# A change to a kernel

A Trainium2 kernel in raw Bass. Each change is traced through the code before it is run; then its result is given, and at the end why.

## The inputs

From the reference program:

~~~python
D_MODEL = 1024
BATCH = 1
SEQ = 1024
DEPTH = 1
CHUNK = 64
HEAD_DIM = 64
NORM_EPS = 1e-6
SB_HEADS = 4
SB_BLOCK = 128
SWA_HEADS = 4
SWA_KV_HEADS = 2
SWA_GROUP = SWA_HEADS // SWA_KV_HEADS
SWA_WINDOW = 128
SWA_WINDOW_CHUNKS = SWA_WINDOW // CHUNK
GLA_HEADS = 4
GLA_DK = 64
GLA_DV = 128
GLA_GATE_RANK = 16
GLA_GATE_TAU = 16.0
SB_W = SB_HEADS * HEAD_DIM
SWA_QW = SWA_HEADS * HEAD_DIM
SWA_KVW = SWA_KV_HEADS * HEAD_DIM
GLA_KW = GLA_HEADS * GLA_DK
GLA_VW = GLA_HEADS * GLA_DV
MIX_W = SB_W + SWA_QW + GLA_VW
IN_SPLITS = (SB_W, SB_W, SB_W, SWA_QW, SWA_KVW, SWA_KVW, GLA_KW, GLA_KW, GLA_VW, GLA_VW, GLA_GATE_RANK)
IN_W = sum(IN_SPLITS)
PEER_HEADS = 8
PEER_KEYS = 128
PEER_EXPERTS = PEER_KEYS * PEER_KEYS
PEER_DQ = 256
PEER_TOPK = 16
PEER_TOKEN_BLOCK = 128
kernel_name = "hybrid_sb_swa_gla_peer_trunk"
F32 = jnp.float32
_drawn_inputs = setup_inputs
def setup_inputs(seed: int = 0) -> dict:
    key = jax.random.key(seed)
    ks = jax.random.split(key, 20)
    n = jax.random.normal
    L, D = DEPTH, D_MODEL
    return {
        "x": n(ks[0], (BATCH, SEQ, D), F32),
        "c": n(ks[1], (BATCH, D), F32),
        "w_ada": n(ks[2], (L, D, 6 * D), F32) * (0.3 * D ** -0.5),
        "b_ada": n(ks[3], (L, 6 * D), F32) * 0.01,
        "g_norm_mix": 1.0 + 0.02 * n(ks[4], (L, D), F32),
        "w_in": n(ks[5], (L, D, IN_W), F32) * D ** -0.5,
        "g_q": 1.0 + 0.02 * n(ks[6], (L, HEAD_DIM), F32),
        "g_k": 1.0 + 0.02 * n(ks[7], (L, HEAD_DIM), F32),
        "sinks": 0.5 * n(ks[8], (L, SWA_HEADS), F32),
        "w_gla_a": n(ks[9], (L, GLA_GATE_RANK, GLA_KW), F32) * GLA_GATE_RANK ** -0.5,
        "b_gla_a": 0.01 * n(ks[10], (L, GLA_KW), F32),
        "g_mix_out": 1.0 + 0.02 * n(ks[11], (L, MIX_W), F32),
        "w_out": n(ks[12], (L, MIX_W, D), F32) * MIX_W ** -0.5,
        "g_norm_ffn": 1.0 + 0.02 * n(ks[13], (L, D), F32),
        "w_peer_q": n(ks[14], (L, D, PEER_HEADS * PEER_DQ), F32) * D ** -0.5,
        "peer_keys": n(ks[15], (L, 2, PEER_KEYS, PEER_DQ // 2), F32) * (PEER_DQ // 2) ** -0.5,
        "peer_u": n(ks[16], (L, PEER_EXPERTS, D), F32) * D ** -0.5,
        "peer_v": n(ks[17], (L, PEER_EXPERTS, D), F32),
    }
def setup_inputs(seed=0):
    import zlib
    import numpy as np
    out = dict(_drawn_inputs(seed))
    spreads = {}
    factors = {'b_ada': 3.414,
     'g_norm_mix': 6.988,
     'g_q': 8.0,
     'g_k': 8.0,
     'sinks': 8.0,
     'w_gla_a': 3.623,
     'b_gla_a': 64.0,
     'g_mix_out': 21.594,
     'g_norm_ffn': 26.198}
    for name, (base, spread) in spreads.items():
        noise = np.random.default_rng([zlib.crc32(name.encode()), seed]).standard_normal(out[name].shape)
        drawn = base * np.exp(spread * noise) if base else spread * noise
        out[name] = __import__('jax').numpy.asarray(drawn.astype(out[name].dtype))
    for name, factor in factors.items():
        out[name] = (out[name] * factor).astype(out[name].dtype)
    return out
~~~

## The kernel

This version passes the check below. Parts that the changes do not touch are left out, as marked.

~~~python
from contextlib import ExitStack
import numpy as np
import concourse.bass as bass
from concourse import mybir
F32 = mybir.dt.float32
F32R = mybir.dt.float32r
BF16 = mybir.dt.bfloat16
U32 = mybir.dt.uint32
ALU = mybir.AluOpType
ACT = mybir.ActivationFunctionType
AX = mybir.AxisListType
LINE = 512
P = 128
T = 1024
NT = T // P
D = 1024
KD = D // P
HALF = 512
EPS = 1e-6
HD = 64
H = 4
DV = 128
CHUNK = 64
NC = T // CHUNK
RANK = 16
TAU = 16.0
PH = 8
KEYS = 128
TOPK = 16
NEG = -1.0e30
SOFT_LINEAR = 30.0
NFM = 8
TMW = 256
NTM = 7
TM_SBV, TM_SWQ, TM_SWK, TM_SWV, TM_GV, TM_GG = 0, 256, 512, 640, 768, 1280
QKG = 6
SWA_ORDER = (0, 2, 1, 3)
NA = 4
NB_TILES = NT - NA
TA = NA * P
TBD = NB_TILES * P
PICKS = P * NA
class Steps:
    def __init__(self, eng, sem):
        self.eng, self.sem, self.n = eng, sem, 0
    def link(self, ins):
        self.n += 1
        ins.then_inc(self.sem, 1)
# ... lines 49 to 57 stand in the diff
        name=nc.get_next_instruction_name(), engine=mybir.EngineType.Activation, ins=[], outs=[],
        act_func_set_id=EXP_AND_LN))
def allocators(nc, ctx):
    def sb(name, shape, dt=F32):
        return ctx.enter_context(nc.sbuf_tensor(name, shape, dt, align_bytes=LINE if dt is F32R else 32))
    def ps(name, shape, dt=F32):
        return ctx.enter_context(nc.psum_tensor(name, shape, dt))
    def sem(name):
        TAKEN.append(nc.alloc_semaphore(name))
        return TAKEN[-1]
    return sb, ps, sem
class Norm:
    def __init__(self, nc, ctx, k, src, which, hi, lo, tag):
        sb, ps, sem = allocators(nc, ctx)
        self.nc, self.k, self.src, self.which, self.hi, self.lo = nc, k, src, which, hi, lo
        self.x = sb(tag + "x", [P, 4, D])
        self.square = sb(tag + "square", [P, D])
        self.ssq = sb(tag + "ssq", [P, NT])
        self.std = sb(tag + "std", [P, NT])
        self.rstd = sb(tag + "rstd", [P, NT])
        self.eps = sb(tag + "eps", [P, 1])
        self.xn = sb(tag + "xn", [P, 2, D])
        self.full = sb(tag + "full", [P, 2, KD, P])
        self.turned = ps(tag + "turned", [P, 2, KD, P])
        self.x_in = [sem(tag + f"x_in{b}") for b in range(4)]
        (self.ssq_ready, self.std_ready, self.rstd_ready, self.normed, self.turned_ready, self.full_ready,
         self.hi_ready, self.lo_ready, self.eps_ready) = map(
            sem, [tag + n for n in ("ssq_ready", "std_ready", "rstd_ready", "normed", "turned_ready", "full_ready",
                                    "hi_ready", "lo_ready", "eps_ready")])
    def columns(self, parts, n):
        per = NT // len(parts)
        return parts[n // per][:, :, n % per * P:(n % per + 1) * P]
    def load(self, sp, n):
        if n >= 4:
            sp.wait_ge(self.normed, n - 3)
        sp.dma_start(self.x[:, n % 4], self.src[n * P:(n + 1) * P, :]).then_inc(self.x_in[n % 4], 16)
    def deviation(self, act, n):
        act.wait_ge(self.x_in[n % 4], 16 * (n // 4 + 1))
        if n == 0:
            act.wait_ge(self.eps_ready, 1)
        self.nc.scalar.activation(self.square[:], self.x[:, n % 4], ACT.Square,
                                  accum_out=self.ssq[:, n:n + 1]).then_inc(self.ssq_ready, 1)
        act.wait_ge(self.ssq_ready, n + 1)
        self.nc.scalar.activation(self.std[:, n:n + 1], self.ssq[:, n:n + 1], ACT.Sqrt, bias=self.eps[:, 0:1],
                                  scale=1.0 / D).then_inc(self.std_ready, 1)
    def split_high(self, act, n):
        act.wait_ge(self.full_ready, n + 1)
        self.nc.scalar.activation(self.columns(self.hi, n), self.full[:, n % 2], ACT.Copy).then_inc(self.hi_ready, 1)
    def prepare(self, dve):
        self.nc.vector.memset(self.eps[:], EPS).then_inc(self.eps_ready, 1)
    def normalise(self, dve, n):
        dve.wait_ge(self.std_ready, n + 1)
        dve.wait_ge(self.x_in[n % 4], 16 * (n // 4 + 1))
# ... lines 111 to 125 left out
    def split_low(self, pool, n):
        pool.wait_ge(self.hi_ready, n + 1)
        self.nc.gpsimd.tensor_tensor(self.columns(self.lo, n), self.full[:, n % 2],
                                     self.columns(self.hi, n).bitcast(F32), ALU.subtract).then_inc(self.lo_ready, 1)
# ... lines 130 to 151 left out
    def on_gpsimd(self, pool):
        for n in range(NT):
            self.split_low(pool, n)
# ... lines 155 to 253 left out
def project_in(nc, k, d, hi, lo, fm, tm, wide_row):
    with ExitStack() as ctx:
# ... lines 256 to 325 left out
        with nc.Block(no_gpsimd_drain=True) as block:
# ... lines 327 to 382 left out
            def _(dve):
# ... lines 384 to 398 left out
                def take(i):
# ... lines 400 to 403 left out
                    if m in (2, 5):
                        gate = (k.gate1, k.gate2)[which][:, at]
                        nc.vector.tensor_tensor(gate, gate, row, ALU.subtract).then_inc(row_taken, 1)
                    elif m == 3:
                        nc.vector.tensor_tensor(k.shift[:, which, js], k.b_col[:, m, js], row[:, 0:HJ],
                                                ALU.subtract).then_inc(row_taken, 1)
                    else:
                        s.link(nc.vector.tensor_tensor(column[:], k.b_col[:, m, js], row[:, 0:HJ], ALU.subtract))
# ... lines 412 to 435 left out
                for n, (kind, j, wide) in enumerate(jobs):
# ... lines 437 to 440 left out
                    nc.vector.tensor_tensor(wlo[:, 0:KD * wide], raw[:, n % 2, 0:KD * wide],
                                            whi[:, n % 2, 0:KD * wide].bitcast(F32), ALU.subtract).then_inc(lo_ready, 1)
# ... lines 443 to 458 left out
            def _(pe):
# ... lines 460 to 481 left out
                for n, (kind, j, wide) in enumerate(jobs):
# ... lines 483 to 489 left out
                    if kind == "pair":
                        wh = whi[:, n % 2].rearrange("p (j k c) -> p k j c", j=2, c=TMW)
                        wl = wlo[:].rearrange("p (j k c) -> p k j c", j=2, c=TMW)
                        low_half, last_half = KD // 2 * (j % 2), j % 2 == 1
                        for i, t in enumerate(turns):
# ... lines 495 to 502 left out
                            for kk in range(KD // 2):
                                for a in (hi, lo):
                                    nc.tensor.matmul(bank(t), a[:, low_half + kk, at], wh[:, kk],
                                                     start=not last_half and kk == 0 and a is hi, stop=False)
                        pe.wait_ge(lo_ready, n + 1)
                        for i, t in enumerate(turns):
                            at = slice(t * P, (t + 1) * P)
                            for kk in range(KD // 2):
                                mm = nc.tensor.matmul(bank(t), hi[:, low_half + kk, at], wl[:, kk], start=False,
# ... lines 512 to 762 left out
def sliding_window(nc, k, d, tm, o):
    W2 = 2 * P
    with ExitStack() as ctx:
# ... lines 766 to 770 left out
        top = sb("sw_top", [P, 2, H])
# ... lines 772 to 792 left out
        with nc.Block(no_gpsimd_drain=True) as block:
# ... lines 794 to 828 left out
            def _(dve):
# ... lines 830 to 842 left out
                for m in range(NT):
# ... lines 844 to 849 left out
                    nc.vector.tensor_reduce(top[:, b], logit[:, b, :, cols(m)], AX.X, ALU.max).then_inc(raw_taken, 1)
# ... lines 851 to 853 left out
                    s.link(nc.vector.scalar_tensor_tensor(below[:, b], top[:, b], -1.0, less_sinks[:], ALU.mult, ALU.min))
# ... lines 855 to 1061 left out
class Clear:
    PIECES = 8
    def __init__(self, nc, ctx, scratch):
# ... lines 1065 to 1067 left out
        self.zero_ready, self.cleared = sem("clear_zero_ready"), sem("clear_cleared")
    def zero(self, pool):
        self.nc.gpsimd.memset(self.zeros[:], 0.0).then_inc(self.zero_ready, 1)
    def part(self, sp, which):
        each = KEYS // (2 * self.PIECES)
        sp.wait_ge(self.zero_ready, 1)
        for piece in range(which * self.PIECES, (which + 1) * self.PIECES):
            dst = self.scratch[piece * each:(piece + 1) * each].rearrange("a i t -> i a t")
            sp.dma_start(dst, self.zeros[:].unsqueeze(1).to_broadcast([P, each, TBD])).then_inc(self.cleared, 16)
    def done(self, sp):
        sp.wait_ge(self.cleared, 16 * 2 * self.PIECES)
class OutWeights:
    def __init__(self, d, first, arrived):
        self.d, self.first, self.arrived = d, first, arrived
# ... lines 1082 to 1084 left out
def project_out_and_norm(nc, k, d, o, w_out, x1, his, los, load_ahead):
    with ExitStack() as ctx:
        sb, ps, sem = allocators(nc, ctx)
        SLOTS = 3
        PIECES = 4
        KQ = KD // PIECES
        hi = sb("po_hi", [P, 2, KD, P], F32R)
        lo = sb("po_lo", [P, 2, KD, P], F32R)
        second, second_low = split_in_place(nc, ctx, "po_w_second", [P, KD, HALF])
        raw, wlo = (w_out.first[0], second), (w_out.first[1], second_low)
        whi = sb("po_whi", [P, 2, KD, HALF], F32R)
        x = sb("po_x", [P, SLOTS, D])
        ssq, std, rstd = (sb("po_" + n, [P, NT]) for n in ("ssq", "std", "rstd"))
        eps = sb("po_eps", [P, 1])
        turned = ps("po_turned", [P, 2, KD, P])
        y = ps("po_y", [P, 2, HALF])
        turned2 = ps("po_turned2", [P, KD, P])
        x_in = [sem(f"po_x_in{b}") for b in range(SLOTS)]
        turned_ready, hi_ready, lo_ready, whi_ready, wlo_ready, y_ready, gated_ready, x1_ready, stored, \
            ssq_ready, std_ready, rstd_ready, normed, turned2_ready, full_ready, hi2_ready, lo2_ready, eps_ready \
            = map(sem, ("po_turned_ready", "po_hi_ready", "po_lo_ready", "po_whi_ready", "po_wlo_ready", "po_y_ready",
                        "po_gated_ready", "po_x1_ready", "po_stored", "n2_ssq_ready", "n2_std_ready", "n2_rstd_ready",
                        "n2_normed", "n2_turned_ready", "n2_full_ready", "n2_hi_ready", "n2_lo_ready", "n2_eps_ready"))
        units = [(s, 2 * p + b) for p in range(NT // 2) for s in range(2) for b in range(2)]
        ends = [units.index((1, t)) for t in range(NT)]
        def rows(a, t):
            return a[t * P:(t + 1) * P, :]
        def columns(parts, t):
            return parts[t // NA][:, :, t % NA * P:(t % NA + 1) * P]
        def slot(t):
            return x[:, t % SLOTS]
        def blocks(t):
            return x[:, t % SLOTS].rearrange("p (k c) -> p k c", k=KD)
        with nc.Block(no_gpsimd_drain=True) as block:
            @block.sync
            def _(sp):
                w_out.load(sp, 1, raw[1])
                for t in range(NT):
                    if t >= SLOTS:
                        sp.wait_ge(lo2_ready, t - SLOTS + 1)
                    sp.dma_start(slot(t), rows(d["x"], t)).then_inc(x_in[t % SLOTS], 16)
                load_ahead(sp)
            @block.gpsimd
            def _(pool):
                def store(t):
                    pool.wait_ge(x1_ready, ends[t] + 1)
                    pool.dma_start(rows(x1, t), o[:, t]).then_inc(stored, 16)
                def split_low(t):
                    pool.wait_ge(hi2_ready, t + 1)
                    nc.gpsimd.tensor_tensor(columns(los, t), blocks(t), columns(his, t).bitcast(F32),
                                            ALU.subtract).then_inc(lo2_ready, 1)
                for p in range(0, NT, 2):
# ... lines 1137 to 1143 stand in the diff
                def split_w(s, q):
                    if q == 0:
                        act.wait_ge(w_out.arrived[s], 16)
                    at = slice(q * KQ, (q + 1) * KQ)
                    nc.scalar.activation(whi[:, s, at], raw[s][:, at], ACT.Copy).then_inc(whi_ready, 1)
                def split_high(t):
                    act.wait_ge(turned_ready, t + 1)
                    if t >= 2:
                        act.wait_ge(y_ready, ends[t - 2] + 1)
                    nc.scalar.activation(hi[:, t % 2], turned[:, t % 2], ACT.Copy).then_inc(hi_ready, 1)
                def deviation(t):
                    act.wait_ge(x1_ready, ends[t] + 1)
                    nc.scalar.activation(slot(t), o[:, t], ACT.Square, accum_out=ssq[:, t:t + 1]).then_inc(ssq_ready, 1)
                    act.wait_ge(ssq_ready, t + 1)
                    nc.scalar.activation(std[:, t:t + 1], ssq[:, t:t + 1], ACT.Sqrt, bias=eps[:, 0:1],
                                         scale=1.0 / D).then_inc(std_ready, 1)
                def modulated_high(t):
                    act.wait_ge(full_ready, t + 1)
                    nc.scalar.activation(columns(his, t), blocks(t), ACT.Copy).then_inc(hi2_ready, 1)
                split_w(0, 0)
                split_high(0)
                for q in range(1, PIECES):
                    split_w(0, q)
                split_high(1)
                for q in range(PIECES):
                    split_w(1, q)
                act.wait_ge(eps_ready, 1)
                for p in range(0, NT, 2):
                    if p:
                        modulated_high(p - 2)
                        modulated_high(p - 1)
                    for t in (p, p + 1):
                        if t + 2 < NT:
                            split_high(t + 2)
                        deviation(t)
                modulated_high(NT - 2)
                modulated_high(NT - 1)
            @block.vector
            def _(dve):
                def split_w(s, q):
                    dve.wait_ge(whi_ready, PIECES * s + q + 1)
                    at = slice(q * KQ, (q + 1) * KQ)
                    nc.vector.tensor_tensor(wlo[s][:, at], raw[s][:, at], whi[:, s, at].bitcast(F32),
                                            ALU.subtract).then_inc(wlo_ready, 1)
                def split_low(t):
                    dve.wait_ge(hi_ready, t + 1)
                    if t >= 2:
                        dve.wait_ge(y_ready, ends[t - 2] + 1)
                    nc.vector.tensor_tensor(lo[:, t % 2], turned[:, t % 2], hi[:, t % 2].bitcast(F32),
                                            ALU.subtract).then_inc(lo_ready, 1)
                def residual(n):
                    s, t = units[n]
                    at = slice(s * HALF, (s + 1) * HALF)
                    dve.wait_ge(y_ready, n + 1)
                    nc.vector.tensor_tensor(o[:, t, at], y[:, n % 2], k.gate1[:, at], ALU.mult).then_inc(gated_ready, 1)
                    dve.wait_ge(gated_ready, n + 1)
                    dve.wait_ge(x_in[t % SLOTS], 16 * (t // SLOTS + 1))
                    nc.vector.tensor_tensor(o[:, t, at], o[:, t, at], x[:, t % SLOTS, at], ALU.add).then_inc(x1_ready, 1)
                def normalise(t):
                    dve.wait_ge(std_ready, t + 1)
                    nc.vector.reciprocal(rstd[:, t:t + 1], std[:, t:t + 1]).then_inc(rstd_ready, 1)
                    dve.wait_ge(rstd_ready, t + 1)
                    nc.vector.tensor_scalar(slot(t), o[:, t], rstd[:, t:t + 1], None, ALU.mult).then_inc(normed, 1)
                def modulate(t):
                    dve.wait_ge(turned2_ready, t + 1)
                    for j in range(KD):
                        last = nc.vector.tensor_scalar(blocks(t)[:, j], turned2[:, j], k.scale[:, 1, j:j + 1],
                                                       k.shift[:, 1, j:j + 1], ALU.mult, ALU.add)
                    last.then_inc(full_ready, 1)
                nc.vector.memset(eps[:], EPS).then_inc(eps_ready, 1)
                split_w(0, 0)
                split_low(0)
                for q in range(1, PIECES):
                    split_w(0, q)
                split_low(1)
                for q in range(PIECES):
                    split_w(1, q)
                for p in range(0, NT, 2):
                    for b in range(2):
                        residual(2 * p + b)
                        if p:
                            modulate(p - 2 + b)
                    for b in range(2):
                        residual(2 * p + 2 + b)
                        if p + b + 2 < NT:
                            split_low(p + b + 2)
# ... lines 1230 to 1235 stand in the diff
                    if t >= 2:
                        pe.wait_ge(lo_ready, t - 1)
                    for j in range(KD):
                        mm = nc.tensor.transpose(turned[:, t % 2, j], o[:, t, j * P:(j + 1) * P], k.ident[:])
                    mm.then_inc(turned_ready, 1)
                def turn_normed(t):
                    pe.wait_ge(normed, t + 1)
                    if t:
                        pe.wait_ge(full_ready, t)
                    for j in range(KD):
                        mm = nc.tensor.transpose(turned2[:, j], slot(t)[:, j * P:(j + 1) * P], k.ident[:])
                    mm.then_inc(turned2_ready, 1)
                turn(0)
                turn(1)
                for n, (s, t) in enumerate(units):
                    if s == 0:
                        pe.wait_ge(lo_ready, t + 1)
                    if n >= 2:
                        pe.wait_ge(gated_ready, n - 1)
                    for kk in range(KD):
                        if t == 0 and kk % KQ == 0:
                            pe.wait_ge(wlo_ready, PIECES * s + kk // KQ + 1)
                        for a, b in ((hi, whi[:, s]), (hi, wlo[s]), (lo, whi[:, s])):
                            mm = nc.tensor.matmul(y[:, n % 2], a[:, t % 2, kk], b[:, kk],
                                                  start=kk == 0 and a is hi and b is not wlo[s],
                                                  stop=kk == KD - 1 and a is lo)
                    mm.then_inc(y_ready, 1)
                    if s == 0:
                        if t + 2 < NT:
                            turn(t + 2)
                        if t >= 2:
                            turn_normed(t - 2)
                turn_normed(NT - 2)
                turn_normed(NT - 1)
PER_HEAD = 12
LEAD = 4
class Ahead:
    def __init__(self, nc, ctx, d, hi, lo, acts, tag, inputs):
        sb, ps, sem = allocators(nc, ctx)
        self.nc, self.src, self.hi, self.lo, self.acts = nc, d["peer_u"], hi, lo, acts
        self.u, self.uhi, self.ulo = inputs.u, inputs.uhi, inputs.ulo
        self.out = sb(tag + "act", [P, 2, TA])
        self.ps = ps(tag + "dots", [P, 2, TA])
        self.u_in = [sem(tag + "u_in0"), sem(tag + "u_in1")]
        self.stored = [sem(tag + "stored0"), sem(tag + "stored1")]
        self.uhi_ready, self.ulo_ready, self.dots_ready, self.gelu_ready = (
            sem(tag + n) for n in ("uhi_ready", "ulo_ready", "dots_ready", "gelu_ready"))
    def load(self, sp, n, c):
        src = self.src[n] if isinstance(n, int) else self.src[bass.ds(n, 1)].rearrange("a p k i -> (a p) k i")
        sp.dma_start(self.u[:, c], src).then_inc(self.u_in[c], 16)
    def load_first(self, sp):
        self.load(sp, 0, 0)
        self.load(sp, 1, 1)
# ... lines 1289 to 1303 left out
    def split_low(self, dve, n, c, first):
        dve.wait_ge(self.uhi_ready, n + 1)
        if not first:
            dve.wait_ge(self.dots_ready, n - 1)
        for kk in (slice(0, KD // 2), slice(KD // 2, KD)):
            last = self.nc.vector.scalar_tensor_tensor(self.ulo[:, c, kk], self.uhi[:, c, kk].bitcast(F32), -1.0,
                                                       self.u[:, c, kk], ALU.mult, ALU.add)
        last.then_inc(self.ulo_ready, 1)
# ... lines 1312 to 1372 left out
def route(nc, k, d, hi, lo, sparse, acts, scratch, inputs, stream):
# ... lines 1374 to 1379 left out
    with ExitStack() as ctx:
# ... lines 1381 to 1386 left out
        before = sb("ro_before", [P, NB_TILES, TOPK])
# ... lines 1388 to 1392 left out
        score = sb("ro_score", [P, 2, NT, KEYS])
        rest = sb("ro_rest", [P, NT, KEYS])
        top = sb("ro_top", [P, 2, NT, TOPK])
        top_at = sb("ro_top_at", [P, 2, NT, TOPK], U32)
# ... lines 1397 to 1420 left out
        with nc.Block(no_gpsimd_drain=True) as block:
# ... lines 1422 to 1444 left out
            def _(pool):
                elements = scratch[:].rearrange("a i t -> (a i t)").unsqueeze(1)
                places = dense_place[:].rearrange("p q t -> p (q t)")
                def split(h, p):
                    pool.wait_ge(hi_ready, 2 * h + p + 1)
                    nc.gpsimd.tensor_tensor(wlo[:, p], raw[:, p], whi[:, p].bitcast(F32),
                                            ALU.subtract).then_inc(lo_ready, 1)
# ... lines 1452 to 1520 left out
            def _(act):
# ... lines 1522 to 1524 left out
                def head(h, first, last):
# ... lines 1526 to 1530 left out
                    def scores(p):
# ... lines 1532 to 1534 left out
                        nc.scalar.activation(score[:, p], s_ps[:], ACT.Copy).then_inc(score_ready, 1)
# ... lines 1536 to 1573 left out
            def _(dve):
                def gates(h, link, low_half):
                    dve.wait_ge(exp_ready, h + 1)
                    link(nc.vector.tensor_reduce(total[:], shifted[:], AX.X, ALU.add))
                    link(nc.vector.reciprocal(inverse[:], total[:]))
                    at, earlier = slice(h * TOPK, (h + 1) * TOPK), slice(0, h * TOPK)
                    nc.vector.scalar_tensor_tensor(dense_expert[:, :, at], second_key[:, NA:, at], float(KEYS),
                                                   first_key[:, NA:, at], ALU.mult, ALU.add)
                    link(nc.vector.tensor_tensor(gate[:, :, at], shifted[:],
                                                 inverse[:].unsqueeze(2).to_broadcast([P, NT, TOPK]), ALU.mult))
                    for t in range(NB_TILES):
                        nc.vector.tensor_scalar(dense_place[:, at, t], dense_expert[:, t, at], float(TBD),
                                                sparse.token[:, t:t + 1], ALU.mult, ALU.add)
                    if h == 0:
                        nc.vector.tensor_copy(dense_gate[:, :, at], gate[:, NA:, at]).then_inc(dense_ready, 1)
                        return
                    for t in range(NB_TILES):
                        shape = [P, TOPK, h * TOPK]
                        same = equal[:, 0:TOPK * h * TOPK].rearrange("p (a b) -> p a b", a=TOPK)
                        link(nc.vector.tensor_tensor(same, dense_expert[:, t, at].unsqueeze(2).to_broadcast(shape),
                                                     dense_expert[:, t, earlier].unsqueeze(1).to_broadcast(shape),
                                                     ALU.is_equal))
                        low_half()
                        link(nc.vector.tensor_tensor(same, same, gate[:, NA + t, earlier].unsqueeze(1).to_broadcast(shape),
                                                     ALU.mult))
                        link(nc.vector.tensor_reduce(before[:, t], same, AX.X, ALU.add))
                    nc.vector.tensor_tensor(dense_gate[:, :, at], gate[:, NA:, at], before[:], ALU.add).then_inc(dense_ready, 1)
                def head(h, first, final=False):
                    low = [2 if first else LEAD]
                    def low_half(count=1):
                        for _ in range(count):
                            n = low[0]
                            ahead.split_low(dve, PER_HEAD * h + n, n % 2, False)
                            low[0] += 1
                    def top16(values, at, source, left, lows, ending=0):
                        for i in range(2):
                            src = left if i else source
                            part = slice(8 * i, 8 * i + 8)
                            for t in range(NT):
                                last = nc.vector.max(values[:, t, part], src[:, t])
                            low_half(lows)
                            link(last)
                            for t in range(NT):
                                last = nc.vector.max_index(at[:, t, part], values[:, t, part], src[:, t])
                            if i == 0:
                                for t in range(NT):
                                    last = nc.vector.match_replace(left[:, t], values[:, t, part], src[:, t], LOWEST)
                            low_half(lows or ending)
                            link(last)
                    if not first:
                        gates(h - 1, link, low_half)
                        if h == 1:
                            low_half(4)
# ... lines 1627 to 1633 stand in the diff
                                                       top[:, 0, :, a:z].unsqueeze(3).to_broadcast([P, NT, z - a, wide]),
                                                       top[:, 1, :, 0:wide].unsqueeze(2).to_broadcast([P, NT, z - a, wide]),
                                                       ALU.add)
                    link(last)
                    top16(best, best_at, cand, cand_rest, 1 if first else 0, 0 if first else 1)
                    nc.vector.tensor_scalar(half_at[:, 0], best_at[:], 4, None, ALU.logical_shift_right)
                    nc.vector.tensor_scalar(half_at[:, 1], best_at[:], 2, None, ALU.logical_shift_right)
                    link(nc.vector.tensor_scalar(mask[:], best_at[:], float(WIDE), float(TOPK - SHORT), ALU.is_lt, ALU.mult))
                    nc.vector.tensor_scalar(mask[:], mask[:], SHORT - 1, None, ALU.bitwise_or)
                    nc.vector.tensor_copy(half[:, 0], half_at[:, 0])
                    link(nc.vector.tensor_scalar(short_row[:], half_at[:, 1], float(ROWS - WIDE // SHORT), None, ALU.add))
                    nc.vector.tensor_tensor(shifted[:], best[:], best[:, :, 0:1].to_broadcast([P, NT, TOPK]),
                                            ALU.subtract).then_inc(shifted_ready, 1)
                    nc.vector.tensor_tensor(half[:, 0], half[:, 0], short_row[:], ALU.max)
# ... lines 1648 to 1654 stand in the diff
                        link(nc.vector.tensor_tensor(pick[:], pick[:],
                                                     top_key[:, p].unsqueeze(2).to_broadcast([P, NT, TOPK, TOPK]),
                                                     ALU.mult))
                        link(nc.vector.tensor_reduce(dst[:, :, bass.ds(h * TOPK, TOPK)], pick[:], AX.X, ALU.add))
                    assert low[0] == PER_HEAD + LEAD + (4 if final else 0), low
                for c in range(2):
                    ahead.split_low(dve, c, c, True)
                links = [0]
                def link(ins):
                    links[0] += 1
                    ins.then_inc(vec, 1)
                    dve.wait_ge(vec, links[0])
                    dve.nop(nofuse=True)
                dve.wait_ge(const_in, 32)
                dve.wait_ge(token_ready, 1)
                for h in range(PH):
                    head(h, h == 0, h == PH - 1)
                low = [PH * PER_HEAD + LEAD + 4]
                def low_half():
                    ahead.split_low(dve, low[0], low[0] % 2, False)
                    low[0] += 1
                low_half()
                gates(PH - 1, link, low_half)
                while low[0] < KEYS - 2:
                    low_half()
                nc.vector.scalar_tensor_tensor(expert[:], second_key[:, 0:NA], float(KEYS), first_key[:, 0:NA],
                                               ALU.mult, ALU.add).then_inc(expert_ready, 1)
                dve.wait_ge(expert_ready, 1)
                nc.vector.tensor_copy(sparse.row[:].rearrange("p q t -> p t q"), expert[:])
                for t in range(NA):
                    nc.vector.tensor_scalar(sparse.place[:, :, t], expert[:, t], float(TA), sparse.token[:, t:t + 1],
                                            ALU.mult, ALU.add)
                nc.vector.tensor_copy(sparse.gate[:].rearrange("p q t -> p t q"), gate[:, 0:NA])
                for n in range(KEYS - 2, KEYS):
                    ahead.split_low(dve, n, n % 2, False)
                dve.wait_ge(ahead.dots_ready, KEYS - 1)
                stream.low_u(dve, 0, 0)
RING = 8
def experts(nc, k, d, hi, lo, total, scratch, acts, sparse, x1, result, stream):
    CH = KEYS
    ST = CH // 2
    NY = 2 * NB_TILES
    HELD = NY // 4
    ADDED = NY - HELD
    PER = PICKS // ST
    assert PER == RING
    with ExitStack() as ctx:
        sb, ps, sem = allocators(nc, ctx)
        u, uhi, ulo, v = stream.u, stream.uhi, stream.ulo, stream.v
        vhi = sb("ex_vhi", [P, 2, 2, D], F32R)
        vlo = sb("ex_vlo", [P, 2, 2, D], F32R)
        g = sb("ex_g", [P, 2, TBD])
# ... lines 1707 to 1728 left out
        which = sparse.row[:].rearrange("p q t -> p (q t)")
# ... lines 1730 to 1961 left out
                        last = nc.vector.tensor_tensor(total[:, t], total[:, t], k.gate2[:], ALU.mult)
                    last.then_inc(gated, 1)
                    dve.wait_ge(gated, t + 1)
                    dve.wait_ge(x1_in[t], 16)
                    nc.vector.tensor_tensor(total[:, t], total[:, t], ring[:, t], ALU.add).then_inc(result_ready, 1)
                weigh_picks(ST - 1, 1, ST // 2 - 1)
                for j in range(2 * PER):
                    add_row(ST - 1, j, False)
                    if j % 2 and j // 2 < ADDED:
                        add(ST - 1, j // 2, False)
                dve.wait_ge(row_added, 2 * PICKS)
                for t in range(NT):
                    if t == NA:
                        dve.wait_ge(held_ready, HELD * ST)
                        dve.wait_ge(y_added, ADDED * ST)
                    finish(t)
class Kept:
    pass
class Sparse:
    def __init__(self, nc, ctx):
        def sb(name, shape, dt=F32):
            return ctx.enter_context(nc.sbuf_tensor(name, shape, dt, side="right"))
        self.token = sb("sp_token", [P, NA])
        self.row = sb("sp_row", [P, P, NA], U32)
        self.place = sb("sp_place", [P, P, NA], U32)
        self.gate = sb("sp_gate", [P, P, NA])
def trunk(nc, d, out):
    TAKEN.clear()
    x1 = nc.dram_tensor("x1_scratch", [T, D], F32)
    gates = nc.dram_tensor("gate_scratch", [KEYS, P, TBD], F32)
    acts = nc.dram_tensor("act_scratch", [KEYS, P, TA], F32)
    with ExitStack() as ctx:
        sb, ps, sem = allocators(nc, ctx)
        k = Kept()
        k.ident = sb("ident", [P, P])
        k.shift, k.scale = sb("shift", [P, 2, KD]), sb("scale", [P, 2, KD])
        k.gate2 = sb("gate2", [P, D])
        with ExitStack() as mix:
            def sbm(name, shape, dt=F32):
                return mix.enter_context(nc.sbuf_tensor(name, shape, dt, side="right"))
            k.gate1 = sbm("gate1", [P, D])
            k.c_act, k.b_col, k.g_col = sbm("c_act", [P, KD]), sbm("b_col", [P, 6, KD]), sbm("g_col", [P, 2, KD])
            k.late_column = sbm("late_column", [P, KD // 2])
            names = ("ident", "neg_tri", "neg_ones", "sb_far", "sb_near")
            with ExitStack() as parts:
                sbp = allocators(nc, parts)[0]
                k.neg_tri, k.neg_ones, k.sb_far, k.sb_near = (sbp(n, [P, P]) for n in names[1:])
                constants = tuple(zip((k.ident, k.neg_tri, k.neg_ones, k.sb_far, k.sb_near), names))
                with ExitStack() as normed:
                    hi, lo = (normed.enter_context(nc.sbuf_tensor(n, [P, KD, T], F32R, side="right", align_bytes=LINE))
                              for n in ("h_hi", "h_lo"))
                    adaln_and_norm(nc, k, d, constants, hi, lo)
                    fm = sbp("fm", [P, NFM, T])
# ... lines 2015 to 2020 stand in the diff
                k.mix_gain = sbp("mix_gain", [P, D])
                w_out = OutWeights(d, split_in_place(nc, mix, "w_out_first", [P, KD, HALF], "right"), [sem(f"w_out_arrived{s}") for s in range(2)])
                sliding_window(nc, k, d, tm, o)
                stick_breaking(nc, k, d, fm, tm, o, w_out, clear)
            hi_b, lo_b = sb("h2_hi_b", [P, KD, TBD], F32R), sb("h2_lo_b", [P, KD, TBD], F32R)
            picks = ctx.enter_context(ExitStack())
            sbp = allocators(nc, picks)[0]
            hi_a, lo_a = sbp("h2_hi_a", [P, KD, TA], F32R), sbp("h2_lo_a", [P, KD, TA], F32R)
# ... lines 2029 to 2035 stand in the diff
        routing.close()
        picks.close()
        total = sb("total", [P, NT, D])
        experts(nc, k, d, hi_b, lo_b, total, gates, acts, sparse, x1, out, stream)
def _layout(inputs):
    def rep(a, shape):
        return np.ascontiguousarray(np.broadcast_to(a, shape))
    def col(a):
        return np.ascontiguousarray(np.asarray(a).reshape(-1, P).T)
    x = {n: np.asarray(a) for n, a in inputs.items()}
    order = np.array(SWA_ORDER)
    w_in = x["w_in"][0]
    cuts = np.cumsum([0, 256, 256, 256, 256, 128, 128, 256, 256, 512, 512, RANK])
    sb_q, sb_k, sb_v, sw_q, sw_k, sw_v, gl_q, gl_k, gl_v, gl_g, gl_r = (
        w_in[:, a:b] for a, b in zip(cuts[:-1], cuts[1:]))
    sw_q = sw_q.reshape(D, H, HD)[:, order].reshape(D, H * HD)
    def blocks(w, wide):
        return np.ascontiguousarray(w.reshape(KD, P, -1, wide).transpose(2, 1, 0, 3).reshape(-1, P, KD * wide))
    b_ada = x["b_ada"][0].reshape(6, D)
    s_idx, t_idx = np.arange(P)[:, None], np.arange(P)[None, :]
    t_pos, key_pos = np.arange(P)[:, None], np.arange(2 * P)[None, :] - P
    chunk_gap = t_pos // CHUNK - np.floor_divide(key_pos, CHUNK)
    slopes = 2.0 ** (-8.0 * np.arange(1, H + 1) / H)
    dist = np.abs(t_pos - key_pos)
    bias = np.where(((chunk_gap == 0) | (chunk_gap == 1))[:, None, :], -slopes[None, :, None] * dist[:, None, :], NEG)
    f = np.float32
    return {
        "x": x["x"][0], "w_ada": x["w_ada"][0], "w_out": x["w_out"][0],
        "c_col": col(x["c"][0]),
        "b_ada_col": np.ascontiguousarray(b_ada.reshape(6, KD, P).transpose(2, 0, 1)),
        "b_gate_rep": rep(b_ada[[2, 5]][None], (P, 2, D)),
        "g_norm_col": np.ascontiguousarray(np.stack([col(x["g_norm_mix"][0]), col(x["g_norm_ffn"][0])], 1)),
        "w_in_fm": blocks(np.concatenate([sb_q, sb_k, gl_q, gl_k], 1), P),
        "w_in_lr": blocks(gl_r, RANK)[0],
        "w_in_tm": blocks(np.concatenate([sb_v, sw_q, sw_k, sw_v, gl_v, gl_g], 1), TMW),
        "qk_gain_rep": rep(np.stack([x["g_q"][0]] * 4 + [x["g_k"][0]] * 2)[None], (P, 6, HD)),
        "swa_bias": bias.astype(f),
        "sinks_rep": rep(x["sinks"][0][None], (P, H)),
        "w_gla_a": x["w_gla_a"][0], "b_gla_col": col(x["b_gla_a"][0]),
        "chunk_fresh": rep((np.arange(T) % CHUNK != 0).astype(f)[None], (P, T)),
        "gla_near": ((s_idx <= t_idx) & (s_idx // CHUNK == t_idx // CHUNK)).astype(np.uint32),
        "g_mix_rep": rep(x["g_mix_out"][0][None], (P, D)),
        "w_peer_q": np.ascontiguousarray(x["w_peer_q"][0].reshape(KD, P, PH, 2, P).transpose(2, 1, 3, 0, 4)),
        "peer_keys_T": np.ascontiguousarray(x["peer_keys"][0].transpose(2, 0, 1)),
        "iota_rep": rep(np.arange(P, dtype=f)[None], (P, P)),
        "peer_u": np.ascontiguousarray(x["peer_u"][0].reshape(KEYS, KEYS, KD, P).transpose(1, 3, 2, 0)),
        "peer_v": np.ascontiguousarray(x["peer_v"][0].reshape(KEYS, KEYS, D).transpose(1, 0, 2)),
        "ident": np.eye(P, dtype=f), "neg_ones": np.full((P, P), -1.0, f),
        "neg_tri": np.where(s_idx >= t_idx, -1.0, 0.0).astype(f),
        "sb_far": np.where(s_idx >= t_idx, NEG, 0.0).astype(f), "sb_near": (s_idx < t_idx).astype(f),
    }
def kernel(**inputs):
# ... lines 2088 to 2098 left out
~~~

## The check

Each version is built for the chip and then run in the instruction-level simulator with its race detector on. The run must end, and the outputs must be finite and agree with the reference within bounds. A version can fail by a data race, a semaphore race, a deadlock, NaN or inf, wrong values, a read of memory that it has not written, or a refusal by the build. The simulator fills memory that was never written with NaN and refuses most reads of bytes that still belong to an earlier tile.

## Change 1, to the kernel above

~~~diff
--- before.py
+++ after.py
@@ -49,9 +49,10 @@
         self.eng.wait_ge(self.sem, self.n)
 TAKEN = []
 def recycle(nc):
+    cleared = [s.num for s in TAKEN]
     nc.clear_and_free_semaphores(list(TAKEN))
+    nc.reset_free_semaphores([n for n in nc.free_semaphores if n not in cleared] + cleared)
     TAKEN.clear()
-    nc.all_engine_barrier()
 EXP_AND_LN = 6
 def load_exp_and_ln(nc):
     nc.scalar.add_instruction(mybir.InstLoadActFuncSet(
@@ -1137,7 +1138,9 @@
                     store(p)
                     store(p + 1)
                     split_low(p)
-                    split_low(p + 1)
+                    if p + 2 < NT:
+                        split_low(p + 1)
+                pool.wait_ge(lo2_ready, NT - 1)
                 pool.wait_ge(stored, 16 * NT)
             @block.scalar
             def _(act):
@@ -1230,6 +1233,9 @@
                         normalise(p + b)
                 modulate(NT - 2)
                 modulate(NT - 1)
+                dve.wait_ge(hi2_ready, NT)
+                nc.vector.tensor_tensor(columns(los, NT - 1), blocks(NT - 1), columns(his, NT - 1).bitcast(F32),
+                                        ALU.subtract)
             @block.tensor
             def _(pe):
                 def turn(t):
@@ -1627,7 +1633,7 @@
                     dve.wait_ge(score_ready, 2 * h + 2)
                     dve.nop(nofuse=True)
                     for p in range(2):
-                        top16(top[:, p], top_at[:, p], score[:, p], rest, 1 if first or not p else 0)
+                        top16(top[:, p], top_at[:, p], score[:, p], rest, 1 if first or final or not p else 0)
                     nc.vector.tensor_copy(top_key[:], top_at[:]).then_inc(score_used, 1)
                     for part, a, z, wide in ((cand[:, :, 0:WIDE], 0, ROWS, TOPK), (cand[:, :, WIDE:], ROWS, TOPK, SHORT)):
                         last = nc.vector.tensor_tensor(part.rearrange("p t (a b) -> p t a b", b=wide),
@@ -1648,7 +1654,7 @@
                     link(nc.vector.tensor_tensor(half_at[:, 1], best_at[:], mask[:], ALU.bitwise_and))
                     link(nc.vector.tensor_copy(half[:, 1], half_at[:, 1]))
                     for p, dst in ((0, first_key), (1, second_key)):
-                        low_half(3 if final else 1)
+                        low_half()
                         link(nc.vector.tensor_tensor(pick[:], half[:, p].unsqueeze(3).to_broadcast([P, NT, TOPK, TOPK]),
                                                      iota[:].unsqueeze(1).unsqueeze(1).to_broadcast([P, NT, TOPK, TOPK]),
                                                      ALU.is_equal))
@@ -2015,6 +2021,7 @@
                     tm = sbp("tm", [P, NT, NTM * TMW])
                     wide_row = sbp("wide_row", [P, T])
                     project_in(nc, k, d, hi, lo, fm, tm, wide_row)
+                recycle(nc)
                 o = sbm("mix_out", [P, NT, D])
                 clear = Clear(nc, parts, gates)
                 gated_linear(nc, k, d, fm, tm, wide_row, o, clear)
@@ -2029,7 +2036,6 @@
             routing = picks.enter_context(ExitStack())
             first = RouteInputs(nc, routing, d)
             project_out_and_norm(nc, k, d, o, w_out, x1, (hi_a, hi_b), (lo_a, lo_b), first.load)
-        recycle(nc)
         sparse = Sparse(nc, ctx)
         stream = ExpertInputs(nc, ctx, d)
         route(nc, k, d, (hi_a, hi_b), (lo_a, lo_b), sparse, acts, gates, first, stream)
~~~

### Trace

1. The diff, hunk by hunk.
- `recycle`: records `cleared`, reorders the free semaphores with the cleared numbers last, and drops `all_engine_barrier()`.
- `project_out_and_norm`, gpsimd: the last trip skips `split_low(7)`. A wait `lo2_ready >= 7` is added before `stored >= 128`.
- Same function, vector: a wait `hi2_ready >= 8` and a subtract into `columns(los, 7)`.
- `route`, vector: in the final head, `top16` for p=1 gets `lows=1`.
- `route`, vector: `low_half(3 if final else 1)` becomes `low_half()`.
- `trunk`: `recycle(nc)` is added after `project_in`.
- `trunk`: `recycle(nc)` is removed after `project_out_and_norm`.

2. Can a cleared semaphore be raised before its clear? After `project_in`, `TAKEN` holds the semaphores of `adaln_and_norm` and `project_in`. They are cleared, then their numbers are placed behind all others. If allocation takes the front of that list, `gated_linear` receives numbers nobody just cleared, and its first waits do not depend on the clear. Cleared numbers come back only when the front part is used up, in a later stage. The engine that clears must pass the intervening block ends first, and those are joined by the block. Which end allocation takes is not printed. The construction puts never-used numbers first, which has a purpose only with allocation from the front. The absent barrier is covered under that order; under the opposite order it would leave a race.

3. Does the clear come after the last use? The call follows the end of the `project_in` block, just as the old call followed the end of the `project_out_and_norm` block. The blocks use `no_gpsimd_drain=True`, so an unfinished Pool instruction is one concern. In `on_gpsimd` the last `split_low(7)` raises `lo_ready` to 8. Its consumer in `project_in` reads `h_lo`, in matmuls such as `a[:, low_half + kk, at]` with `a` being `lo`. Whatever orders those reads after the write also finishes the instruction before the clear. The tail of the adaln block is left out, so this closes only as far as the old code needs `h_lo` complete.

4. Do later stages hold cleared semaphores? `Clear(nc, parts, gates)` allocates `clear_zero_ready` and `clear_cleared` after the new call. `OutWeights` gets `w_out_arrived0/1` after it too. `RouteInputs` and `Ahead` come later still. None of these was in `TAKEN` at the clear. The old call no longer stands between `first.load` and `route`, so it can touch no pending load semaphore.

5. Do the semaphores suffice? The core has 256. Previously one segment ran from adaln through `project_out_and_norm`, then `route` and `experts`. Now the second segment runs from `gated_linear` through `experts`. `project_out_and_norm` takes 3 + 18 = 21, `Clear` 2, `OutWeights` 2, `Ahead` 8. The other counts are left out, so no total can be formed; what is printed shows no shortage.

6. Pool counts in `project_out_and_norm`. Trip p=0 splits 0 and 1 (`lo2_ready` 2); p=2 gives 4; p=4 gives 6; p=6 has `8 < 8` false and splits only 6, giving 7. The wait for `NT - 1 = 7` is exactly met. The SP queue needs `lo2_ready >= t - 2`, at t=7 the value 5, also met. The new wait finishes all Pool writes of `los` before the block ends, which matters with the Pool drain switched off. `stored` reaches 16 × 8 = 128, the full total, so sharing one semaphore between DMAs is harmless here.

7. The new vector subtract. Who wrote its inputs? `blocks(7)` is `x[:, 1]`, written by `modulate(7)`, whose last instruction raises `full_ready` to 8. `modulated_high(7)` waits for 8, writes `columns(his, 7)` and raises `hi2_ready` to 8. The vector wait for 8 therefore covers both the `his` write and its own earlier `modulate` writes, so the same-engine read-after-write hazard the Trainium skill describes under VectorE's DRAIN is closed by a semaphore chain. ACT does not wait on anything later from vector, so no cycle arises.

8. Operands and range: `columns(los, 7)` is `los[1][:, :, 384:512]`, shape [128, 8, 128], within TBD = 512. Both inputs have that shape, start at partition 0 and are in SBUF. Output F32R and `.bitcast(F32)` match the vector form used in `split_low`. Pool wrote columns 0 to 383 of `los[1]` only, so there is no overlap. No `then_inc` follows. It is the last vector instruction; the block leaves out only the gpsimd drain, so the vector result is complete before `route` reads it.

9. Counts of `low_half` in the final head (h=7). Start 4. `gates(6)` adds 4 (n=4..7). `top16` p=0 adds 2 per pass, so 4 (8..11). p=1 now adds 4 (12..15). The `best` call with lows 0, ending 1 adds 2 (16, 17). The last loop adds 1 + 1 (18, 19). The end is 20, and the assertion asks 12 + 4 + 4 = 20. The old sum was 4+4+4+0+2+6 = 20. For h=0: 2+4+4+4+2 = 16. For h=3: 4+4+4+0+2+2 = 16. All hold. The next piece is 8 × 12 + 8 = 104, following 84 + 19 = 103.

10. Can the earlier pieces wait in a circle? Piece n waits for `uhi_ready >= n + 1` and `dots_ready >= n - 1`. Formerly the final head split up to piece 13 before `shifted_ready`; now it splits up to 17, that is chunk 101, needing `uhi_ready >= 102`. If ACT waited for `shifted_ready` 8 before producing chunk 100 or 101, vector and ACT would block each other. The old vector code reads `exp_ready` 8 only after piece 104, so ACT's exponential may stand anywhere from after chunk 97 up to a few chunks beyond 103. A `last` argument of ACT's `head` exists, but lines 1536 to 1573 are left out. No printed line puts the exponential before chunk 101.

11. The other consumer of this order is `score_used`, raised after both `top16` calls. In the final head no later scores need it, so delaying that copy by four pieces cannot stop a following head. Buffer reuse stays guarded: `ulo` slot n % 2 is rewritten only after `dots_ready >= n - 1`, for example chunk 96 after 95 dots.

12. Weighing: the vector subtract, the Pool counts and the piece counts all come out exact. The open points are a deadlock if ACT's final exponential stands early, and a semaphore race if the free list is taken from the other end. Neither follows from a printed line. The riskiest new access is the vector read of `his` and `blocks(7)`, closed by `dve.wait_ge(hi2_ready, NT)`. The forecast is a pass, with deadlock as the main alternative.

Verdict before the run: it passes the check (chance of passing: 71 in 100).

### Result

The version passed the check. It also gave the right result on a Trainium2 chip.

## Why change 1 passed

A near version failed with a data race:

~~~text
RaceCondition: Single-core race (core 0)
READ(h2_lo_b) without proper synchronization with prior op WRITE(h2_lo_b) which is Pool instruction #158, but this READ is only synchronized with Pool instructions through #157.
Prior Instruction I-4611 :  PL TensorTensor wait:S[n2_hi_ready]>=6 out=[dt.float32r@h2_lo_b_set+128:[[4096, 128], [512, 8], [1, 128]]] in=[dt.float32@po_x_set+2048:[[3072, 128], [1, 1024]], dt.float32@h2_hi_b_set+128:[[4096, 128], [512, 8], [1, 128]]] op=AluOpType.subtract  update:S[n2_lo_ready]++1
[cut]
~~~

From that version to this one:

~~~diff
--- before.py
+++ after.py
@@ -1141,4 +1141,5 @@
                     if p + 2 < NT:
                         split_low(p + 1)
+                pool.wait_ge(lo2_ready, NT - 1)
                 pool.wait_ge(stored, 16 * NT)
             @block.scalar
~~~

The easiest place to break was the hand-over of `los` from Pool to `route`. The block is opened with `no_gpsimd_drain=True`, so its end does not wait for Pool's compute instructions. Without the added wait, the only wait on Pool's splits is SP's `sp.wait_ge(lo2_ready, t - SLOTS + 1)`, whose last value, at t=7, is 5. That covers `split_low(0)` to `split_low(4)`. `pool.wait_ge(stored, 16 * NT)` counts only DMAs.

The near version's message fits this exactly. Its write waits for `n2_hi_ready` 6 and starts at column 128 of `h2_lo_b`, so it is `split_low(5)` (#158). The read was ordered only through #157, which is `split_low(4)`. The reader is not named; likely it is a `route` matmul.

The older kernel lacked this wait too, but called `recycle(nc)`, with its `all_engine_barrier()`, right after this stage. Likely that ordered the writes. The change removes both the call and the barrier.

`pool.wait_ge(lo2_ready, NT - 1)` makes Pool wait for all 7 of its splits before leaving. The eighth runs on vector behind `dve.wait_ge(hi2_ready, NT)`. The deciding rule comes from the message and the code, and agrees with the skill's GPSIMD page: completion gates whatever waits on the instruction's semaphore; it does not hold back the next Pool instruction.

The trace in hindsight. Step 6 decided it: the new wait completes all Pool writes of `los` while the drain is off. No step says that the removed `recycle(nc)` and barrier had likely ordered those writes; step 4 treats the removal only as a semaphore matter.

Step 10 is true but narrow in "before producing chunk 100 or 101": the pieces moved ahead of `shifted_ready` are n=14 to 17, so an ACT wait before any of chunks 98 to 101 would have blocked.

Step 12 is narrow in "The riskiest new access is the vector read": the near version raced on Pool's write of `h2_lo_b`, which is not a new access.

Steps 2, 3, 5 and 10 rested on left-out lines, and step 8 on a guess about the block's end. The pass settles the feared deadlock, semaphore race and shortage for this version.

To carry over. When a change removes a semaphore recycle or barrier after a block built with `no_gpsimd_drain=True`, take the highest value any wait asks of each Pool counter and check that it covers every Pool write the next stage reads.
